# A change to a kernel

A Trainium2 kernel in raw Bass. Each change is traced through the code before it is run; then its result is given, and at the end why.

## The inputs

From the reference program:

~~~python
D_MODEL = 1024
BATCH = 1
SEQ = 256
DEPTH = 2
DEC_BATCH = 8
DEC_SEQ = 8
PAST_LEN = 256
PAGE_SIZE = 128
N_A_LAYERS = DEPTH // 2
N_B_LAYERS = DEPTH - N_A_LAYERS
A_HEADS = 8
A_DV = D_MODEL // A_HEADS
A_DK = A_DV // 2
A_HK = A_HEADS * A_DK
A_HV = A_HEADS * A_DV
A_PROJ = 2 * A_HK + 2 * A_HV + 2 * A_HEADS
MLSTM_CHUNK = 64
B_HEADS = 8
B_HD = D_MODEL // B_HEADS
B_HW = B_HEADS * B_HD
MOBA_BLOCK = 256
MOBA_TOPK = 3
PROMPT_Q_BLOCK = 16
D_FF = 2816
EPS = 1e-6
kernel_name = "yoco_mlstm_moba_macaron_step"
F32 = jnp.float32
_drawn_inputs = setup_inputs
def setup_inputs(seed: int = 0) -> dict:
    key = jax.random.key(seed)
    ks = jax.random.split(key, 24)
    n_pages = PAST_LEN // PAGE_SIZE
    n_pool = (DEC_BATCH * n_pages * 5) // 4
    nrm = jax.random.normal
    x_prompt = nrm(ks[0], (BATCH, SEQ, D_MODEL), F32)
    x_sample = nrm(ks[1], (DEC_BATCH, DEC_SEQ, D_MODEL), F32)
    state_c = 0.1 * nrm(ks[2], (N_A_LAYERS, DEC_BATCH, A_HEADS, A_DK, A_DV), F32)
    state_n = 0.1 * nrm(ks[3], (N_A_LAYERS, DEC_BATCH, A_HEADS, A_DK), F32)
    state_m = 0.5 * nrm(ks[4], (N_A_LAYERS, DEC_BATCH, A_HEADS), F32)
    cache_k = nrm(ks[5], (n_pool, PAGE_SIZE, B_HEADS, B_HD), F32)
    cache_v = nrm(ks[6], (n_pool, PAGE_SIZE, B_HEADS, B_HD), F32)
    page_table = jax.random.permutation(ks[7], n_pool)[:DEC_BATCH * n_pages].reshape(DEC_BATCH, n_pages).astype(jnp.int32)
    g_norm = 1.0 + 0.02 * nrm(ks[8], (DEPTH, 3, D_MODEL), F32)
    w_ffn_in = nrm(ks[9], (DEPTH, 2, D_MODEL, 2 * D_FF), F32) * D_MODEL ** -0.5
    w_ffn_out = nrm(ks[10], (DEPTH, 2, D_FF, D_MODEL), F32) * D_FF ** -0.5
    w_in_a = nrm(ks[11], (N_A_LAYERS, D_MODEL, A_PROJ), F32) * D_MODEL ** -0.5
    b_gate_a = jnp.concatenate([0.1 * nrm(ks[12], (N_A_LAYERS, A_HEADS), F32),
                                3.0 + 0.1 * nrm(ks[13], (N_A_LAYERS, A_HEADS), F32)], axis=-1)
    g_head_a = 1.0 + 0.02 * nrm(ks[14], (N_A_LAYERS, A_HV), F32)
    w_out_a = nrm(ks[15], (N_A_LAYERS, A_HV, D_MODEL), F32) * A_HV ** -0.5
    g_kv = 1.0 + 0.02 * nrm(ks[16], (D_MODEL,), F32)
    w_kv = nrm(ks[17], (D_MODEL, 2 * B_HW), F32) * D_MODEL ** -0.5
    w_q_b = nrm(ks[18], (N_B_LAYERS, D_MODEL, B_HW), F32) * D_MODEL ** -0.5
    w_out_b = nrm(ks[19], (N_B_LAYERS, B_HW, D_MODEL), F32) * B_HW ** -0.5
    g_final = 1.0 + 0.02 * nrm(ks[20], (D_MODEL,), F32)
    return {"x_prompt": x_prompt, "x_sample": x_sample, "state_c": state_c, "state_n": state_n,
            "state_m": state_m, "cache_k": cache_k, "cache_v": cache_v, "page_table": page_table,
            "g_norm": g_norm, "w_ffn_in": w_ffn_in, "w_ffn_out": w_ffn_out, "w_in_a": w_in_a,
            "b_gate_a": b_gate_a, "g_head_a": g_head_a, "w_out_a": w_out_a, "g_kv": g_kv,
            "w_kv": w_kv, "w_q_b": w_q_b, "w_out_b": w_out_b, "g_final": g_final}
def setup_inputs(seed=0):
    import zlib
    import numpy as np
    out = dict(_drawn_inputs(seed))
    spreads = {}
    factors = {'g_head_a': 5.491, 'g_kv': 8.074, 'g_final': 8.649}
    for name, (base, spread) in spreads.items():
        noise = np.random.default_rng([zlib.crc32(name.encode()), seed]).standard_normal(out[name].shape)
        drawn = base * np.exp(spread * noise) if base else spread * noise
        out[name] = __import__('jax').numpy.asarray(drawn.astype(out[name].dtype))
    for name, factor in factors.items():
        out[name] = (out[name] * factor).astype(out[name].dtype)
    return out
~~~

## The kernel

This version passes the check below. Parts that the changes do not touch are left out, as marked.

~~~python
from contextlib import ExitStack
import concourse.bass as bass
from concourse import mybir
D = 1024
KT = D // 128
TP, NB, TS = 256, 8, 8
NS = NB * TS
T = TP + NS
FF = 2816
FK = FF // 128
HALF = FK // 2
H = 8
DK, DV = 64, 128
HP = H // 2
PAST, PAGE = 256, 128
# ... lines 16 to 21 left out
QKV_UNITS, O_UNITS = 8, 4
C_ID, C_ONE, C_CAP, C_ND, C_NDS, C_BM, C_SL, C_B4 = 0, 128, 256, 704, 1088, 1376, 1384, 1392
C_COLS = 1396
QB, SLOT, RB = 4, 32, 160
R_HALF, R_MUL, R_NEG, R_DEL, R_M0 = 0, 256, 576, 896, 904
R_COLS = 1224
P_G, P_HEAD, P_BI, P_BF = 0, 64, 72, 73
P_COLS = 74
N_A0, N_A1, N_A2, N_KV, N_B0, N_B1, N_B2, N_FIN = range(8)
# ... lines 31 to 34 left out
        self.eng, self.sem, self.n = eng, sem, 0
# ... lines 36 to 39 left out
def trunk_program(nc, w_in, w_out, w_a, w_oa, w_kv, w_q, w_ob, w_gate, x_in, par_in, con_in, row_in,
# ... lines 41 to 46 left out
    with ctx:
        def sb(name, shape, dt=f32, where=ctx):
            return where.enter_context(nc.sbuf_tensor(name, shape, dt))
        def sem(name):
            return ctx.enter_context(nc.semaphore(name))
# ... lines 52 to 57 left out
        rms = sb("rms", [128, T])
        norm_room = sb("norm_room", [128, 4 * T])
        root, sqsum = norm_room[:, 0:T], norm_room[:, T:2 * T]
        sq = norm_room[:, 2 * T:4 * T].rearrange("p (s t) -> p s t", s=2)
# ... lines 62 to 72 left out
        par = sb("par", [128, P_COLS])
        wg = sb("wg", [128, KT, 40])
        epsc = sb("epsc", [128, 1])
        pages = sb("pages", [1, NB * NPG], i32)
        mhalf = sb("mhalf", [128, 3])
        rcol = sb("rcol", [128, 3])
        with ExitStack() as ov:
            with ExitStack() as own:
# ... lines 81 to 101 left out
                c0 = sb("c0", [128, 2, 4, DV + 1], f32, own)
                cn = sb("cn", [128, 4, DV + 1], f32, own)
# ... lines 104 to 124 left out
        ident, ones = con[:, C_ID:C_ID + 128], con[:, C_ONE:C_ONE + 128]
        spread_ident = ident.rearrange("p (a x) -> p a x", a=4)[:, :, 0:2 * TS]
        bank = [ctx.enter_context(nc.psum_tensor(f"bank{i}", [128, 512], f32)) for i in range(8)]
# ... lines 128 to 156 left out
        x_ready = sem("x_chunk_ready")
        hh_done = sem("h_hi_done")
        hl_done = sem("h_lo_done")
        sq_done = sem("squares_done")
        sum_done = sem("square_sum_done")
        ssq_done = sem("square_total_done")
        root_done = sem("root_done")
        rms_done = sem("rms_done")
        s_dve = sem("vector_steps")
# ... lines 166 to 172 stand in the diff
        gates_mm = sem("gates_multiplied")
        wgg_done = sem("gate_weights_scaled")
        abs_done = sem("gate_abs_done")
        ln_done = sem("gate_log_done")
        dm_done = sem("m0_minus_m_done")
        mt_done = sem("m_rows_done")
# ... lines 179 to 190 left out
        rcol_root = sem("token_roots_done")
        rcol_done = sem("token_factors_done")
# ... lines 193 to 210 left out
        c0_load = [sem("state_c_loaded0"), sem("state_c_loaded1")]
# ... lines 212 to 214 left out
        cn_done = sem("sample_state_done")
        cn_out = sem("sample_state_stored")
# ... lines 217 to 248 left out
        U_A = at; at += QKV_UNITS + O_UNITS
        U_OA = at; at += 4
# ... lines 251 to 260 left out
        V_LAST = (U_A + 3, U_A + 5, U_KV + 5, U_KV + 7)
        P_A = FK
        P_OA = P_A + 4
        P_KV = P_OA + FK
        P_Q = P_KV + 4 + FK
        P_OB = P_Q + 4
        P_FFN = [0, P_OA, P_KV + 4, P_OB]
# ... lines 268 to 273 stand in the diff
            return raw[:, 0, 512 * q:512 * q + 512].rearrange("p (c k x) -> p c k x", c=2, k=2)
        sq_room = k_all
        block = ctx.enter_context(nc.Block())
        def cached_at(r):
            return r - U_OB - 1 + EARLY if U_OB < r <= U_OB + RING_CACHE else None
        def unit_at(r):
            return r if r <= U_OB else r - RING_CACHE
# ... lines 281 to 289 left out
        def _(sp):
            def slot_free(r):
                before = r - RAW
                if before >= 0 and cached_at(before) is None:
                    sp.wait_ge(lo_done, unit_at(before) + 1)
                elif before >= 0:
                    sp.wait_ge(kv_used, cached_at(before) + 1)
            def load(r, src, w):
                slot_free(r)
                sp.dma_start(raw[:, r % RAW, 0:w], src).then_inc(loaded[r % RAW], 16)
            def ffn(f):
                base = raw_of(U_FFN[f])
                for k in range(RAW):
                    if f == 0 and k == 0:
                        for q in range(4):
                            sp.dma_start(raw[:, 0, 512 * q:512 * q + 512], w_in[0, 0][:, 512 * q:512 * q + 512]
                                         ).then_inc(w0_piece[q] if q < 3 else loaded[0], 16)
                            if q == 0:
                                sp.dma_start(par[:, :], par_in).then_inc(s_par, 16)
                            sp.dma_start(x[:, 2 * q:2 * q + 2, :], x_in[:, 2 * q:2 * q + 2, :]).then_inc(s_x[q], 16)
                        continue
                    if f == 0 and k == 1:
                        half = PAIR // 2
                        sp.dma_start(raw[:, 1, 0:half], w_in[0, 1][:, 0:half]).then_inc(w1_half, 16)
                        sp.dma_start(raw[:, 1, half:PAIR], w_in[0, 1][:, half:PAIR]).then_inc(loaded[1], 16)
                        continue
                    load(base + k, w_in[f, k], PAIR)
                    if f == 0 and k == 2:
                        sp.dma_start(con[:, :], con_in).then_inc(s_con, 16)
                        sp.dma_start(row[:, :], row_in).then_inc(s_con, 16)
                        sp.dma_start(wg[:, :, :], w_gate).then_inc(s_con, 16)
                        sp.dma_start(pages[:, :], pt_in).then_inc(s_pg, 16)
                with sp.Fori(0, (FK - RAW) // RAW) as i:
                    for j in range(RAW):
                        sp.wait_ge(lo_done, i * RAW + (U_FFN[f] + j + 1))
                        sp.dma_start(raw[:, (base + j) % RAW, 0:PAIR],
# ... lines 326 to 332 left out
            for k in range(QKV_UNITS + O_UNITS):
                load(U_A + k, w_a[k], PAIR)
            for k in range(4):
                load(U_OA + k, w_oa[k], PAIR)
# ... lines 337 to 343 left out
            sp.wait_ge(s_pg, 16)
            def page_of(c, j):
                at = NPG * (c % NB) + j
                page = sp.value_load(pages[0:1, at:at + 1], min_val=0, max_val=kc_in.shape[0] - 1)
                return (kc_in if c < NB else vc_in)[bass.ds(page, 1), :, :].rearrange("a p c -> p (a c)")
            def load_cache(c):
                r = raw_of_cache(c)
                slot_free(r)
                for j in range(NPG):
                    sp.dma_start(raw[:, r % RAW, j * 1024:j * 1024 + 1024], page_of(c, j)
                                 ).then_inc(loaded[r % RAW], 16)
            sp.wait_ge(unit_done, U_Q)
            def load_early(c, j):
                sp.dma_start(early_keys[c][j], page_of(c, j)).then_inc(early_loaded[c], 16)
            load_early(0, 0)
            load_early(0, 1)
            load_early(1, 0)
            load_cache(EARLY)
            sp.wait_ge(rms_done, 5)
            load_early(1, 1)
            for c in range(EARLY + 1, CACHE):
                load_cache(c)
# ... lines 366 to 375 stand in the diff
        @block.tensor
        def _(pe):
            def passes(out, wh, wl, mh, ml, first, last):
                pe.matmul(out, wh, mh, start=first, stop=False)
                pe.matmul(out, wh, ml, start=False, stop=False)
                return pe.matmul(out, wl, mh, start=False, stop=last)
            def chunk(out, s, c):
                for kt in range(KT):
                    mm = chunk_part(out, s, c, kt)
                return mm
# ... lines 386 to 389 left out
            def split_at_kt(count):
                return lambda kt: pe.wait_ge(hl_done, count + kt + 1)
            def pair_unit(n, p, n_at, p_at, h_wait=None, between=None, added=None, last_of_h=False):
                pe.wait_ge(lo_done, n + 1)
                if added:
                    pe.wait_ge(x_ready, added)
# ... lines 396 to 401 left out
                else:
                    for kt in range(KT):
# ... lines 404 to 407 left out
                        for c in range(2):
                            mm = chunk_part(bank[b + c][:, 0:T], n_at % 2, c, kt)
                        if last_of_h and kt < KT - 1:
                            mm.then_inc(h_free, 1)
                    mm.then_inc(unit_done, 1)
# ... lines 413 to 419 left out
            def total(j):
                if j == 0:
                    pe.wait_ge(sum_first, 1)
                    pe.wait_ge(s_con, 48)
                else:
                    pe.wait_ge(sum_done, KT * j)
                    pe.wait_ge(root_done, j)
                if j in (1, 3):
                    token_totals()
                pe.matmul(bank[6][:, 0:T], ones, sqsum[:, :], start=True, stop=True).then_inc(ssq_done, 1)
            def first_units():
# ... lines 431 to 433 left out
                for kt in range(KT):
# ... lines 435 to 439 left out
                    for c in range(2):
                        mm = chunk_part(bank[c][:, 0:T], 0, c, kt)
                mm.then_inc(unit_done, 1)
# ... lines 443 to 453 left out
            def ffn(f, h_wait, between, behind=None, values=0):
# ... lines 455 to 466 left out
                def out_chunk(m, m_at, wait_hidden):
                    out = bank[4 + m_at % 2][:, 0:T]
                    if m_at >= 2:
                        pe.wait_ge(x_ready, m + (XB[f] - 1))
                    for part in range(2):
                        pe.wait_ge(lo_done, m * 2 + (u + FK + part + 1))
                        s = (u + FK + part) % 2
                        for kt in range(HALF):
# ... lines 475 to 477 left out
                            mm = passes(out, w_hi[:, s, kt * 128:kt * 128 + 128],
                                        w_lo[:, s, kt * 128:kt * 128 + 128],
                                        f_hi[:, g, :], f_lo[:, g, :], g == 0, g == FK - 1)
                        mm.then_inc(unit_done, 1)
# ... lines 482 to 507 left out
            def value_unit(n, half, outs, last_of_h=False, sample_wait=None):
                pe.wait_ge(lo_done, n + 1)
                ks = range(4 * half, 4 * half + 4)
                if last_of_h and half:
                    for kt in ks:
                        for t in range(3):
                            mm = value_tile(n % 2, kt, t, outs[t])
                            if t < 2 and kt == KT - 1:
                                mm.then_inc(v_mm, 1)
                            if t == 1 and kt < KT - 1:
                                mm.then_inc(h_free, 1)
                else:
                    for t in range(3):
                        if t == 2 and sample_wait:
                            sample_wait()
                        for kt in ks:
                            mm = value_tile(n % 2, kt, t, outs[t])
# ... lines 525 to 530 left out
            def gates():
                total(1)
                pe.wait_ge(wgg_done, KT)
                for kt in range(KT):
                    mm = pe.matmul(bank[7][0:40, 0:T], wg[:, kt, :], x[:, kt, :],
                                   start=(kt == 0), stop=(kt == KT - 1))
                mm.then_inc(gates_mm, 1)
            def turn_rows():
# ... lines 539 to 543 left out
                for a in range(4):
                    at = TP + 2 * TS * a
                    mm = pe.matmul(bank[6][SLOT * a:SLOT * a + SLOT, 384:392], rows[:, at:at + SLOT],
# ... lines 547 to 549 left out
                for half in range(2):
                    mm = pe.matmul(bank[7][:, 0:32], row[:, R_HALF + 128 * half:R_HALF + 128 * half + 128],
# ... lines 552 to 554 left out
            def turn_keys(t):
# ... lines 556 to 560 left out
                for hp in range(HP):
                    mm = pe.transpose(bank[6 + t % 2][0:w, hp * 128:hp * 128 + 128],
# ... lines 563 to 582 left out
            def scores_of_two(h):
# ... lines 584 to 591 left out
                for keys, queries, at in ((slice(0, 128), slice(0, 256), 0), (slice(128, 256), slice(128, 256), 256),
                                          (slice(256, 384), slice(256, 320), 384)):
                    w = queries.stop - queries.start
                    for g in range(2):
                        r = slice(64 * g, 64 * g + 64)
                        mm = pe.matmul(score_bank[g][:, at:at + w], kT[r, hp, keys], qT[r, hp, queries],
                                       start=True, stop=True)
                mm.then_inc(head_s, 1)
            def head_outputs(h):
                W = DV + 1
# ... lines 602 to 616 left out
                for a in range(4):
                    at = 384 + 2 * TS * a
                    mm = pe.matmul(o[SLOT * a:SLOT * a + SLOT, 2 * W:3 * W], pmat[:, at:at + SLOT], v_tok[:, 2, h, :],
# ... lines 620 to 624 left out
                if h % 2 == 0:
                    for t in range(2):
                        for a in range(4):
                            pe.matmul(bank[2][32 * a:32 * a + 32, 0:DV + 1], kw[:, t, h * 64 + 32 * a:h * 64 + 32 * a + 32],
                                      v_tok[:, t, h + a // 2, :], start=(t == 0), stop=(t == 1),
                                      skip_group_check=True)
            def sample_states(h):
                pe.wait_ge(kwm_done, h + 1)
                for a in range(2):
                    for g in range(2):
                        r = slice(32 * g, 32 * g + 32)
                        mm = pe.matmul(state_part[2 * g + a], kwm[r, h % 2, 2 * a:2 * a + 2, :].rearrange("t b d -> t (b d)"),
# ... lines 637 to 689 left out
            units(U_KV, P_KV, 0, 1, h_wait=split_at_kt(4 * KT), between=lambda: total(3))
            pe.wait_ge(x_ready, 3 * KT)
            units(U_KV, P_KV, 1, 4)
            pe.wait_ge(hs_done, 4)
            pe.wait_ge(root_done, 4)
            pe.wait_ge(rcol_root, 2)
# ... lines 696 to 701 left out
            units(U_Q, P_Q, 0, 1, h_wait=split_at_kt(6 * KT), between=lambda: total(4))
# ... lines 703 to 709 left out
            def prompt_turn(h):
# ... lines 711 to 713 left out
                for i in range(3):
                    mm = pe.transpose(bank[6][:, i * 128:i * 128 + 128],
                                      pp[:, h % 2, i * 128:i * 128 + 128], ident)
                mm.then_inc(pr_t, 1)
# ... lines 718 to 729 left out
            def cache_scores(b):
# ... lines 731 to 735 left out
                for g in range(2):
                    out = bank[2 * g + b // 4]
                    if b < EARLY:
                        for j in range(NPG):
                            for k in range(QB):
                                c = (QB * g + k) * 128
                                mm = pe.matmul(out[SLOT * k:SLOT * k + SLOT, j * PAGE:j * PAGE + PAGE],
                                               q_spread[:, QB * g + k, b // 4, own], early_keys[b][j][:, c:c + 128],
                                               start=False, stop=(b % 4 == 3), skip_group_check=True)
                    else:
                        keys = raw[:, raw_of_cache(b) % RAW, :].rearrange("p (j h k) -> p j h k", j=NPG, h=H)
                        for k in range(QB):
                            mm = pe.matmul(out[SLOT * k:SLOT * k + SLOT, 0:PAST], q_spread[:, QB * g + k, b // 4, own],
                                           keys[:, :, QB * g + k, :], start=False, stop=(b % 4 == 3),
                                           skip_group_check=True)
                mm.then_inc(kv_used, 1)
            def turn_probs(i):
# ... lines 753 to 757 left out
                pe.transpose(bank[r][0:w, 256:384], ss[:, r, PAST + SLOT - w:PAST + SLOT], ident).then_inc(sm_t, 1)
            def cache_outputs(b):
# ... lines 760 to 770 left out
                for g in range(2):
                    r = 2 * g + q
                    for pg in range(NPG):
                        for k in range(QB):
                            v = pg * 1024 + (QB * g + k) * 128
                            mm = pe.matmul(outs[g][SLOT * k:SLOT * k + SLOT, :],
                                           p_spread[:, pg, r, k, own], raw[:, raw_at % RAW, v:v + 128],
                                           start=False, stop=(b % 4 == 3 and pg == 1), skip_group_check=True)
                    if g == 0 and b == NB - 1:
                        mm.then_inc(sm_og, 1)
                mm.then_inc(kv_used, 1)
            def turn_early_outputs():
                pe.wait_ge(sm_oc, 2)
                for g in range(2):
                    mm = pe.transpose(bank[4][:, g * 128:g * 128 + 128], o_rows[:, 2 * g, :], ident)
                mm.then_inc(sm_ot, 1)
            def turn_late_outputs(g):
# ... lines 788 to 793 left out
                pe.transpose(bank[5 - g][:, 0:128], o_rows[:, 2 * g + 1, :], ident).then_inc(sm_ot, 1)
            pe.wait_ge(pair_free, P_Q + 3)
            pe.wait_ge(x_ready, 4 * KT)
# ... lines 797 to 822 left out
                    if h == 5:
                        turn_early_outputs()
            turn_late_outputs(0)
            turn_late_outputs(1)
            prompt_outputs(H - 1)
            def attended_at_kt(kt):
                pe.wait_ge(pr_lo, kt + 1)
# ... lines 830 to 836 stand in the diff
            def split(n, n_at, r_val):
                for part in range(2):
                    split_half(n, n_at, r_val, part)
            def split_half(n, n_at, r_val, part):
                w = width(n_at) // 2
                if part == 0:
                    sc.wait_ge(loaded[raw_of(n_at) % RAW], r_val)
                    if n_at >= 2:
                        sc.wait_ge(unit_done, n - 1)
                sc.activation(w_hi[:, n_at % 2, part * w:part * w + w],
                              raw[:, raw_of(n_at) % RAW, part * w:part * w + w], ACT.Copy).then_inc(hi_done, 1)
# ... lines 848 to 850 left out
            def update(j, m, norm, xr):
                sc.wait_ge(*xr)
                if norm is not None:
                    h_split(m, norm)
                square(j, m)
            def square(j, m):
                c = KT * (j - 1) + m
                if c >= 2:
                    sc.wait_ge(sum_done, c - 1)
                sc.activation(sq[:, m % 2, :], x[:, m, :], ACT.Square).then_inc(sq_done, 1)
            def h_split(m, norm):
                sc.activation(h_hi[:, m, :], x[:, m, :], ACT.Copy,
                              scale=par[:, P_G + KT * norm + m:P_G + KT * norm + m + 1]).then_inc(hh_done, 1)
            def root_of(j):
                sc.wait_ge(ssq_done, j + 1)
                if j >= 1:
                    sc.wait_ge(rms_done, j)
                sc.activation(root[:, :], bank[6][:, 0:T], ACT.Sqrt, bias=epsc[:, 0:1], scale=1.0 / D
                              ).then_inc(root_done, 1)
                if j in (1, 3):
                    sc.activation(rcol[:, :], bank[6][:, 320:323], ACT.Sqrt, bias=epsc[:, 0:1], scale=1.0 / D
                                  ).then_inc(rcol_root, 1)
            def hidden(f, k, k_at):
# ... lines 874 to 879 left out
                sc.activation(dst, up[:, k_at % 2, :], ACT.Copy).then_inc(hid_hi, 1)
            def ffn(f, j_out, norm, post, xbase):
# ... lines 882 to 886 left out
                        split(i * 4 + n, n, i * 16 + loads_after(raw_of(n)))
                        hidden(f, i * 4 + (j - 1), j - 1)
                split_at(u + FK)
                hidden(f, FK - 2, FK - 2)
                split_at(u + FK + 1)
                hidden(f, FK - 1, FK - 1)
                split_at(u + FK + 2)
# ... lines 894 to 899 stand in the diff
            sc.wait_ge(s_par, 16)
            for q in range(4):
                if q < 3:
                    sc.wait_ge(w0_piece[q], 16)
                else:
                    sc.wait_ge(loaded[0], 16)
                sc.activation(piece(w_hi[:, 0, :], q), raw_piece(q), ACT.Copy
# ... lines 907 to 911 left out
            def first_post():
                half = PAIR // 2
                sc.wait_ge(w1_half, 16)
                sc.activation(w_hi[:, 1, 0:half], raw[:, 1, 0:half], ACT.Copy).then_inc(hi_done, 1)
                sc.wait_ge(loaded[1], 16)
                sc.activation(w_hi[:, 1, half:PAIR], raw[:, 1, half:PAIR], ACT.Copy).then_inc(hi_done, 1)
                for i in range(2):
                    sc.activation(sq_room[:, 4 * i:4 * i + 4, :], x[:, 4 * i:4 * i + 4, :], ACT.Square
# ... lines 920 to 922 left out
                root_of(0)
# ... lines 924 to 931 left out
                for i in range(2):
                    sc.activation(sel[32 * i:32 * i + 8, :, :],
                                  ident[0:8, 0:8].unsqueeze(2).to_broadcast([8, H, 128]), ACT.Copy).then_inc(sel_done, 1)
            ffn(0, 1, N_A1, first_post, 0)
            def gather_samples(count):
                sc.wait_ge(hl_done, count)
                for i, part in enumerate((h_hi, h_lo)):
                    sc.activation(hs[:, :, 64 * i:64 * i + 64], part[:, :, TP:T].bitcast(f32), ACT.Copy
                                  ).then_inc(hs_done, 1)
            def keep_prompt_values(i):
                sc.wait_ge(rcol_done, i // 2 + 1)
                for t in range(2):
                    sc.wait_ge(v_mm, 2 * i + t + 1)
                    sc.activation(v_tok[:, t, 4 * (i % 2):4 * (i % 2) + 4, 0:DV],
                                  V_BANKS[i][t].rearrange("p (h d) -> p h d", h=4), ACT.Copy,
                                  scale=rcol[:, t:t + 1]).then_inc(v_kept, 1)
            def lower_sample_values(i):
# ... lines 949 to 951 left out
                sc.activation(v_part, V_BANKS[i][2][64:128, :], ACT.Copy, scale=rcol[64:128, 2:3]).then_inc(v_half, 1)
            def tanh(c):
                sc.wait_ge(o_kept, c + 1)
                sc.activation(og[:, c, :], og[:, c, :], ACT.Tanh, scale=0.5).then_inc(tanh_done, 1)
# ... lines 956 to 962 left out
            sc.activation(fa[:, :], fa[:, :], ACT.Ln, bias=1.0).then_inc(ln_done, 1)
# ... lines 964 to 969 left out
            sc.activation(rows[96:104, 0:T], mt[:, :], ACT.Exp, scale=-1.0).then_inc(rows_b, 1)
# ... lines 971 to 973 left out
            sc.activation(neg_hl[0:8, :], neg[:, :], ACT.Copy).then_inc(neg_hi, 1)
# ... lines 975 to 985 left out
            sc.activation(cols[:, 2, 96:104], bank[6][:, 384:392], ACT.Copy).then_inc(cols_done, 1)
# ... lines 987 to 990 left out
            def decay(h):
                sc.wait_ge(d_done, h + 1)
                sc.wait_ge(qm_done, 2 * h + 2)
                sc.activation(dmat[:, 128:256], bank[4][:, 128:256], ACT.Exp, bias=cols[:, 0, h:h + 1]).then_inc(w_done, 1)
                for part in (slice(0, 128), slice(256, 448)):
                    sc.activation(dmat[:, part], dmat[:, part], ACT.Exp).then_inc(w_done, 1)
            def head_squares(h):
# ... lines 998 to 1000 left out
                sc.activation(den[:, :].unsqueeze(2),
                              bank[6][:, 0:3 * (DV + 1)].rearrange("p (t d) -> p t d", t=3)[:, :, DV:DV + 1],
                              ACT.Square).then_inc(ssq_h, 1)
                for t in range(3):
                    sc.activation(junk[:, t, :], bank[6][:, t * (DV + 1):t * (DV + 1) + DV], ACT.Square,
                                  accum_out=ssqh[:, t:t + 1]).then_inc(ssq_h, 1)
            def prompt_state(h):
# ... lines 1008 to 1010 left out
                sc.activation(cpn[:, :], bank[2][:, 0:DV + 1], ACT.Copy).then_inc(cp_done, 1)
            def head_scale(h):
# ... lines 1013 to 1015 left out
                for t in range(3):
                    sc.activation(ot[:, t, :], bank[6][:, t * (DV + 1):t * (DV + 1) + DV], ACT.Copy,
                                  scale=scl[:, t:t + 1]).then_inc(ot_done, 1)
            def z_split(h):
                sc.wait_ge(z_done, h + 1)
                sc.wait_ge(half_gain, 1)
                sc.activation(h_hi[:, h, :], og[:, h, :], ACT.Copy, scale=par[:, P_HEAD + h:P_HEAD + h + 1]
                              ).then_inc(hh_done, 1)
            decay(0)
            split_at(U_A + 9)
            tanh(0)
            for h in range(H):
# ... lines 1028 to 1030 left out
                if h + 1 < H:
                    decay(h + 1)
                    for k, part in HALVES.get(h, ()):
                        split_half(U_A + k, U_A + k, loads_after(U_A + k), part)
                    head_scale(h)
                    if h + 2 == H:
                        sc.wait_ge(unit_done, U_OA)
# ... lines 1038 to 1051 stand in the diff
                    update(2, 2 * k + c, None, (x_ready, KT + 2 * k + c + 1))
                if k < 2:
                    split_at(U_OA + 3 + k)
            def resplit(norm, n, x_last, stage):
                for m in range(KT):
                    if m < KT - 1:
                        sc.wait_ge(h_free, (KT - 1) * stage + m + 1)
                    else:
                        sc.wait_ge(unit_done, n + 1)
                    if m == KT - 2:
                        sc.wait_ge(x_ready, x_last)
                    h_split(m, norm)
            def after_oa():
                resplit(N_A2, U_OA + 3, 2 * KT, 0)
# ... lines 1066 to 1068 left out
                root_of(2)
                sc.wait_ge(s_out, 16)
                sc.wait_ge(cn_out, 16 * H)
# ... lines 1072 to 1074 left out
            update(3, KT - 1, N_KV, (x_ready, 3 * KT))
            root_of(3)
# ... lines 1077 to 1090 left out
            update(4, KT - 1, N_B1, (x_ready, 4 * KT))
# ... lines 1092 to 1102 left out
            def prompt_copy(h):
# ... lines 1104 to 1106 left out
                sc.activation(pt[:, h % 2, :], bank[6][:, 0:384], ACT.Copy).then_inc(pr_tc, 1)
            def prompt_hi(h):
                sc.wait_ge(pr_o, h + 1)
                sc.activation(h_hi[:, h, 0:TP], bank[7][:, 0:TP], ACT.Copy).then_inc(pr_hi, 1)
# ... lines 1111 to 1118 left out
            def early_hi():
                sc.wait_ge(sm_ot, 1)
                sc.activation(h_hi[:, :, TP:TP + SLOT], bank[4][:, 0:256].rearrange("p (h x) -> p h x", h=H),
                              ACT.Copy).then_inc(sm_hi, 1)
            def late_hi(g):
                sc.wait_ge(sm_ot, g + 2)
                sc.activation(h_hi[:, 4 * g:4 * g + 4, TP + SLOT:T],
                              bank[5 - g][:, 0:128].rearrange("p (h x) -> p h x", h=QB),
                              ACT.Copy).then_inc(sm_hi, 1)
# ... lines 1128 to 1151 left out
            for k in range(3):
                split_at(U_OB + 2 + k)
                for c in range(2):
                    update(5, 2 * k + c, None, (x_ready, 4 * KT + 2 * k + c + 1))
            def after_ob():
                resplit(N_B2, U_OB + 3, 5 * KT, 2)
                square(5, 6)
                square(5, 7)
# ... lines 1160 to 1167 stand in the diff
            def split(n, n_at):
                split_half(n, n_at, 0)
                split_half(n, n_at, 1)
            def split_half(n, n_at, part):
                w = width(n_at) // 2
                c = slice(part * w, part * w + w)
                ve.wait_ge(hi_done, n * 2 + (part + 1))
                ins = ve.tensor_tensor(w_lo[:, n_at % 2, c], raw[:, raw_of(n_at) % RAW, c],
                                       w_hi[:, n_at % 2, c].bitcast(f32), ALU.subtract)
                if part:
                    ins.then_inc(lo_done, 1)
# ... lines 1179 to 1181 left out
            def h_lo_of(m, norm, count):
                ve.wait_ge(hh_done, count)
                ve.scalar_tensor_tensor(out=h_lo[:, m, :], in0=x[:, m, :],
                                        scalar=par[:, P_G + KT * norm + m:P_G + KT * norm + m + 1],
                                        in1=h_hi[:, m, :].bitcast(f32), op0=ALU.mult, op1=ALU.subtract
                                        ).then_inc(hl_done, 1)
            def rms_of(j):
                ve.wait_ge(root_done, j + 1)
                ve.reciprocal(rms[:, :], root[:, :]).then_inc(rms_done, 1)
                if j in (1, 3):
                    ve.wait_ge(rcol_root, j // 2 + 1)
                    ve.reciprocal(rcol[:, :], rcol[:, :]).then_inc(rcol_done, 1)
                ve.wait_ge(rms_done, j + 1)
            def scaled(f, k, k_at, p):
                b = 4 if f == 0 and isinstance(k, int) and k == 2 else 2 * ((P_FFN[f] + k_at) % 2)
                ve.wait_ge(unit_done, k + (U_FFN[f] + 1))
                ve.tensor_tensor(gate[:, k_at % 2, :], bank[b][:, 0:T], rms[:, :], ALU.mult).then_inc(gate_ready, 1)
                ve.tensor_tensor(up[:, k_at % 2, :], bank[b + 1][:, 0:T], rms[:, :], ALU.mult).then_inc(pair_free, 1)
            def hidden(f, k, k_at):
# ... lines 1201 to 1203 left out
                ve.tensor_tensor(up[:, k_at % 2, :], up[:, k_at % 2, :], act[:, k_at % 2, :], ALU.mult
# ... lines 1205 to 1211 left out
            def add_out(f, m):
                ve.wait_ge(unit_done, U_FFN[f] + FK + 2 * m + 2)
                ve.scalar_tensor_tensor(out=x[:, m, :], in0=bank[4 + m % 2][:, 0:T], scalar=0.5,
                                        in1=x[:, m, :], op0=ALU.mult, op1=ALU.add).then_inc(x_ready, 1)
            def add_pair(u, p, k):
                ve.wait_ge(unit_done, u + k + 1)
                b = 2 * ((p + k) % 2)
                for c in range(2):
                    ve.tensor_tensor(x[:, 2 * k + c, :], bank[b + c][:, 0:T], x[:, 2 * k + c, :], ALU.add
                                     ).then_inc(x_ready, 1)
# ... lines 1222 to 1282 left out
            def project(k):
                b = 2 * ((P_A + k) % 2)
                ve.wait_ge(unit_done, U_A + k + 1)
# ... lines 1286 to 1294 left out
            def keep_sample_values(i):
                ve.wait_ge(unit_done, V_LAST[i] + 1)
                ve.wait_ge(v_half, i + 1)
                ve.wait_ge(rcol_done, i // 2 + 1)
                ve.scalar_tensor_tensor(out=v_tok[0:NS, 2, 4 * (i % 2):4 * (i % 2) + 4, 0:DV],
                                        in0=V_BANKS[i][2][0:NS, :].rearrange("p (h d) -> p h d", h=4),
                                        scalar=rcol[0:NS, 2:3], in1=v_part.rearrange("p (h d) -> p h d", h=4),
                                        op0=ALU.mult, op1=ALU.add).then_inc(v_sum, 1)
            def keep_gate(c):
                if c % 2:
                    ve.wait_ge(unit_done, U_A + QKV_UNITS + c // 2 + 1)
                else:
                    ve.wait_ge(o_even, c // 2 + 1)
                ve.tensor_tensor(og[:, c, :], bank[0][:, 0:T], rms[:, :], ALU.mult).then_inc(o_kept, 1)
# ... lines 1309 to 1317 left out
            ve.scalar_tensor_tensor(out=fa[:, :], in0=fz[:, :], scalar=-1.0, in1=fz[:, :],
                                    op0=ALU.mult, op1=ALU.max).then_inc(abs_done, 1)
# ... lines 1320 to 1383 left out
            def spread_queries(h):
                hp, r = h // 2, slice(64 * (h % 2), 64 * (h % 2) + 64)
                for half in range(2):
                    ve.tensor_tensor(
# ... lines 1388 to 1390 left out
                        ALU.mult).then_inc(qm_done, 1)
# ... lines 1392 to 1398 left out
            def weights(h):
                ve.wait_ge(head_s, h // 2 + 1)
                ve.wait_ge(w_done, 3 * h + 3)
                ve.tensor_tensor(pmat[:, 0:448], score_bank[h % 2][:, 0:448], dmat[:, :], ALU.mult).then_inc(p_done, 1)
            def variances(h):
                ve.wait_ge(ssq_h, 4 * h + 4)
                chain.link(ve.scalar_tensor_tensor(out=den[:, :].unsqueeze(2), in0=den[:, :].unsqueeze(2), scalar=EPS,
                                                   in1=least[:, :, h:h + 1], op0=ALU.mult, op1=ALU.max))
                ve.scalar_tensor_tensor(out=var[:, :], in0=ssqh[:, :], scalar=1.0 / DV, in1=den[:, :],
                                        op0=ALU.mult, op1=ALU.add).then_inc(s_in, 1)
            def states(h):
                ve.wait_ge(head_st, h + 1)
                ve.wait_ge(cp_done, h // 2 + 1)
                if h >= 1:
                    ve.wait_ge(cn_out, 16 * h)
                for a in range(4):
                    ins = ve.scalar_tensor_tensor(
                        out=cn[:, a, :], in0=c0[:, h % 2, a, :], scalar=acb[:, a, h:h + 1],
                        in1=state_part[a], op0=ALU.mult, op1=ALU.add)
                ins.then_inc(cn_done, 1)
            def gated(h):
                ve.wait_ge(ot_tr, h + 1)
                ve.wait_ge(tanh_done, h + 1)
                ve.scalar_tensor_tensor(out=og[:, h, :], in0=og[:, h, :], scalar=1.0, in1=bank[3][:, 0:T],
                                        op0=ALU.add, op1=ALU.mult).then_inc(z_done, 1)
            def z_split(h):
                ve.wait_ge(hh_done, 2 * KT + h + 1)
                ve.wait_ge(half_gain, 1)
                ve.scalar_tensor_tensor(out=h_lo[:, h, :], in0=og[:, h, :], scalar=par[:, P_HEAD + h:P_HEAD + h + 1],
                                        in1=h_hi[:, h, :].bitcast(f32), op0=ALU.mult, op1=ALU.subtract
                                        ).then_inc(hl_done, 1)
# ... lines 1430 to 1433 left out
            split_at(U_A + 9)
# ... lines 1435 to 1437 left out
            for h in range(H):
                if h + 1 < H:
                    decay(h + 1)
                    spread_queries(h + 1)
                ve.wait_ge(head_o, h + 1)
                if h + 1 < H:
# ... lines 1444 to 1454 stand in the diff
                    for k, part in HALVES.get(h, ()):
                        split_half(U_A + k, U_A + k, part)
                    keep_gate(h + 1)
                    if h + 2 == H:
                        z_split(0)
                    gated(h)
                    if h + 2 == H:
                        z_split(1)
                else:
# ... lines 1464 to 1472 stand in the diff
            split_at(U_OA + 3)
            add_pair(U_OA, P_OA, 2)
            split_at(U_OA + 4)
            def after_oa():
                for m in range(KT):
                    if m == KT - 2:
                        add_pair(U_OA, P_OA, 3)
                    h_lo_of(m, N_A2, 3 * KT + m + 1)
                split_at(U_FFN[1] + 1)
                rms_of(2)
                ve.wait_ge(s_out, 16)
                ve.wait_ge(cn_out, 16 * H)
                ve.wait_ge(cp_out_s, 16 * H // 2)
            ffn(1, N_KV, 4 * KT, after_oa)
            def kv_post(k):
                b = 2 * ((P_KV + k) % 2)
                ve.wait_ge(unit_done, U_KV + k + 1)
                for c in range(2):
                    ins = ve.tensor_tensor(k_all[:, 2 * k + c, :], bank[b + c][:, 0:T], rms[:, :], ALU.mult)
# ... lines 1492 to 1495 left out
            rms_of(3)
# ... lines 1497 to 1534 left out
            def prompt_bias(h):
# ... lines 1536 to 1538 left out
                ve.scalar_tensor_tensor(out=pp[:, h % 2, :], in0=con[:, C_ND:C_ND + 384], scalar=SLOPE[h],
                                        in1=bank[5][:, 0:384], op0=ALU.mult, op1=ALU.add).then_inc(pr_b, 1)
# ... lines 1541 to 1562 left out
            def spread_probs(i):
# ... lines 1564 to 1571 left out
                ve.reciprocal(sst[:, 2, r:r + 1], sst[:, 1, r:r + 1]).then_inc(sm_r, 1)
            def last_rows():
                ve.wait_ge(kv_used, 2 * NB)
                ve.wait_ge(sm_r, 4)
                ve.tensor_scalar(o_rows[:, 3, :], bank[2][:, 0:DV], sst[:, 2, 3:4], None, ALU.mult
# ... lines 1577 to 1607 left out
                split_at(U_OB + 2 + k)
            def after_ob():
                for m in range(KT):
                    if m == KT - 2:
                        add_pair(U_OB, P_OB, 3)
                    h_lo_of(m, N_B2, 7 * KT + m + 1)
                split_at(U_FFN[3] + 1)
# ... lines 1615 to 1629 stand in the diff
                        gp.wait_ge(ssq_done, j)
                        gp.tensor_copy(sqsum[:, :], sq[:, m % 2, :]).then_inc(sum_done, 1)
                    else:
                        gp.wait_ge(sum_done, c)
                        gp.tensor_tensor(sqsum[:, :], sqsum[:, :], sq[:, m % 2, :], ALU.add).then_inc(sum_done, 1)
            gp.memset(epsc[:, :], EPS).then_inc(s_set, 1)
            gp.memset(sel[:, :, :].bitcast(f32), 0.0).then_inc(sel_set, 1)
            gp.memset(mhalf[:, :], -0.5).then_inc(s_set, 1)
            gp.memset(v_tok[:, :, :, DV:DV + 1], 1.0).then_inc(s_set, 1)
            gp.memset(v_tok[:, 2, :, 0:DV], 0.0).then_inc(s_set, 1)
            gp.wait_ge(s_set, 4)
            add_squares(1)
            gp.wait_ge(unit_done, U_A)
            gp.memset(neg_hl[:, :].bitcast(f32), 0.0)
            gp.memset(rows[:, T:T + 2 * TS], 1.0)
            gp.memset(rows[:, 0:T], 0.0).then_inc(zero_done, 1)
            gp.memset(kT[:, :, T:384], 0.0).then_inc(zero_done, 1)
            gp.memset(cols[:, 2, :], 1.0).then_inc(zero_done, 1)
            gp.memset(pmat[:, 448:512], 0.0)
            gp.memset(qm[:, :, :, :], 0.0).then_inc(zero_done, 1)
            for h in range(2):
                gp.dma_start(c0[:, h, :, :], c0_in[h]).then_inc(c0_load[h], 16)
            gp.wait_ge(mo_done, 2)
            gp.dma_start(m_out, mo[:, :]).then_inc(s_out, 16)
# ... lines 1654 to 1666 stand in the diff
            gp.wait_ge(v_sum, 4)
            gp.dma_start(k_out, k_all[:, :, :]).then_inc(s_out, 16)
            gp.dma_start(v_out, v_tok[:, :, :, 0:DV]).then_inc(s_out, 16)
            add_squares(4)
            gp.wait_ge(unit_done, U_Q)
            gp.memset(q_spread[:, :, :, :], 0.0).then_inc(spread_set, 1)
# ... lines 1673 to 1679 stand in the diff
    p = np.arange(128)[:, None]
    con[:, C_ID:C_ID + 128] = np.eye(128)
    con[:, C_ONE:C_ONE + 128] = 1.0
    s, t = p, np.arange(256)[None, :]
    con[:, C_CAP:C_CAP + 256] = np.where(s <= t, 0.0, -BIG)
    con[:, C_CAP + 256:C_CAP + 384] = np.where(s <= t[:, :128], 0.0, -BIG)
# ... lines 1686 to 1706 left out
def _pair_units(w, first, second):
# ... lines 1708 to 1710 left out
    for u, (i, j) in enumerate(zip(first, second)):
# ... lines 1712 to 1721 left out
def kernel(**inputs):
# ... lines 1723 to 1735 left out
    par = np.zeros((128, P_COLS), np.float32)
# ... lines 1737 to 1746 left out
    c0 = np.empty((H, 2, DK, 4, DV + 1), np.float32)
    c0[..., 0:DV] = a["state_c"][0].reshape(4, 2, H, DK, DV).transpose(2, 1, 3, 0, 4)
    c0[..., DV] = a["state_n"][0].reshape(4, 2, H, DK).transpose(2, 1, 3, 0)
# ... lines 1750 to 1792 left out
~~~

## The check

Each version is built for the chip and then run in the instruction-level simulator with its race detector on. The run must end, and the outputs must be finite and agree with the reference within bounds. A version can fail by a data race, a semaphore race, a deadlock, NaN or inf, wrong values, a read of memory that it has not written, or a refusal by the build. The simulator fills memory that was never written with NaN and refuses most reads of bytes that still belong to an earlier tile.

## Change 1, to the kernel above

~~~diff
--- before.py
+++ after.py
@@ -166,7 +166,10 @@
         s_act = sem("scalar_steps")
         s_out = sem("outputs_stored")
         s_y = sem("y_stored")
-        y_done = sem("y_chunk_done")
+        y_done = sem("y_part_done")
+        y_gained = sem("y_chunk_times_gain")
+        y_factor = sem("y_factor_spread")
+        tok_first = sem("first_seven_token_totals")
         mo_done = sem("last_m_gathered")
         spread_set = sem("spread_zeros_set")
         cp_out_s = sem("prompt_state_stored")
@@ -268,6 +271,7 @@
         HALVES = {1: ((10, 0),), 2: ((10, 1),), 3: ((11, 0),), 4: ((11, 1),), 5: ((12, 0),), 6: ((12, 1),),
                   7: ((13, 0), (13, 1))}
         XB = [0, 2 * KT, 3 * KT, 5 * KT]
+        Y_PARTS = ((0, 2), (2, 4), (4, 6), (6, 7), (7, 8))
         def piece(t, q):
             return t.rearrange("p (c k x) -> p c k x", c=2, k=KT)[:, :, 2 * q:2 * q + 2, :]
         def raw_piece(q):
@@ -366,10 +370,10 @@
             for k in range(1, 4):
                 load(raw_of(U_OB + k), w_ob[k], PAIR)
             ffn(3)
-            for m in range(KT):
-                sp.wait_ge(y_done, m + 1)
-                sp.dma_start(y_out[:, m, :], x[:, m, :]).then_inc(s_y, 16)
-            sp.wait_ge(s_y, 16 * KT)
+            for i, (m, e) in enumerate(Y_PARTS):
+                sp.wait_ge(y_done, i + 1)
+                sp.dma_start(y_out[:, m:e, :], x[:, m:e, :]).then_inc(s_y, 16)
+            sp.wait_ge(s_y, 16 * len(Y_PARTS))
             sp.wait_ge(cn_out, 16 * H)
             sp.wait_ge(cp_out_s, 16 * H // 2)
             sp.wait_ge(s_out, 16 * 3)
@@ -830,7 +834,23 @@
                 pe.wait_ge(sm_lo, kt // 4 + 2)
             units_to_x(U_OB, P_OB, 4 * KT, 0, 4, attended_at_kt)
             ffn(3, split_at_kt(7 * KT), None, lambda: total(5))
-            total(6)
+            pe.wait_ge(sum_done, KT * 6 + 7)
+            pe.wait_ge(root_done, 6)
+            for t in range(3):
+                mm = pe.matmul(bank[6][:, 320 + t:321 + t], norm_room[:, T + 128 * t:T + 128 * t + 128], ones[:, 0:1],
+                               start=(t == 0), stop=False, skip_group_check=True)
+            mm.then_inc(tok_first, 1)
+            pe.wait_ge(sq_done, KT * 7)
+            for t in range(3):
+                mm = pe.matmul(bank[6][:, 320 + t:321 + t], norm_room[:, 2 * T + 128 * t:2 * T + 128 * t + 128],
+                               ones[:, 0:1], start=False, stop=True, skip_group_check=True)
+            mm.then_inc(ssq_done, 1)
+            pe.wait_ge(rcol_done, 3)
+            for t in range(3):
+                n = min(128, T - 128 * t)
+                mm = pe.matmul(bank[7][:, 128 * t:128 * t + n], rcol[0:n, t:t + 1].to_broadcast([n, 128]),
+                               ident[0:n, 0:n], start=True, stop=True)
+            mm.then_inc(y_factor, 1)
         @block.scalar
         def _(sc):
             chain = Chain(sc, s_act)
@@ -894,6 +914,9 @@
                 for m in range(1, KT):
                     split_at(u + FK + 2 * m + 1)
                     update(j_out, m - 1, norm, (x_ready, xbase + m))
+                    if f == 3 and m <= 6:
+                        sc.activation(x[:, m - 1, :], x[:, m - 1, :], ACT.Copy,
+                                      scale=par[:, P_G + KT * N_FIN + m - 1:P_G + KT * N_FIN + m]).then_inc(y_gained, 1)
                     split_at(u + FK + 2 * m + 2)
             sc.wait_ge(s_set, 1)
             sc.activation(root[:, 0:1], epsc[:, :], ACT.Sqrt)
@@ -1038,14 +1061,16 @@
                         z_split(0)
                         z_split(1)
                     tanh(h + 1)
+                    if h + 2 == H:
+                        z_split(2)
                 else:
-                    z_split(2)
-                    z_split(3)
+                    for g in range(3, 6):
+                        z_split(g)
                     head_scale(h)
-                    for g in range(4, H):
-                        z_split(g)
+                    z_split(6)
                     for k, part in HALVES.get(h, ()):
                         split_half(U_A + k, U_A + k, loads_after(U_A + k), part)
+                    z_split(7)
             split_at(U_OA + 2)
             for k in range(3):
                 for c in range(2):
@@ -1160,8 +1185,14 @@
                 split_at(U_FFN[3] + 1)
                 root_of(5)
             ffn(3, 6, None, after_ob, 5 * KT)
-            update(6, KT - 1, None, (x_ready, 6 * KT))
-            root_of(6)
+            sc.activation(rcol[:, 0:1], epsc[:, :], ACT.Sqrt)
+            sc.wait_ge(x_ready, 6 * KT)
+            sc.wait_ge(sum_done, KT * 6 + 7)
+            sc.wait_ge(tok_first, 1)
+            sc.activation(sq[:, 0, :], x[:, KT - 1, :], ACT.Square).then_inc(sq_done, 1)
+            sc.wait_ge(ssq_done, 7)
+            sc.activation(rcol[:, :], bank[6][:, 320:323], ACT.Sqrt, bias=epsc[:, 0:1], scale=1.0 / D
+                          ).then_inc(rcol_root, 1)
         @block.vector
         def _(ve):
             chain = Chain(ve, s_dve)
@@ -1444,11 +1475,12 @@
                     spread_keys(h + 1)
                 if h % 2 == 0:
                     weights(h + 1)
+                if h + 1 == H:
+                    z_split(2)
                 variances(h)
                 if h % 2 and h + 1 < H:
                     weights(h + 1)
                 if h + 1 == H:
-                    z_split(2)
                     z_split(3)
                 states(h)
                 if h + 1 < H:
@@ -1464,9 +1496,9 @@
                     for g in range(4, H - 1):
                         z_split(g)
                     gated(h)
+                    split_half(U_OA + 1, U_OA + 1, 0)
                     z_split(h)
-                    for k, part in HALVES.get(h, ()):
-                        split_half(U_A + k, U_A + k, part)
+                    split_half(U_OA + 1, U_OA + 1, 1)
             add_pair(U_OA, P_OA, 0)
             split_at(U_OA + 2)
             add_pair(U_OA, P_OA, 1)
@@ -1615,15 +1647,22 @@
                 rms_of(5)
             ffn(3, None, 0, after_ob)
             add_out(3, KT - 1)
-            rms_of(6)
-            for m in range(KT):
-                ve.scalar_tensor_tensor(out=x[:, m, :], in0=x[:, m, :],
-                                        scalar=par[:, P_G + KT * N_FIN + m:P_G + KT * N_FIN + m + 1],
-                                        in1=rms[:, :], op0=ALU.mult, op1=ALU.mult).then_inc(y_done, 1)
+            ve.wait_ge(rcol_root, 3)
+            ve.reciprocal(rcol[:, :], rcol[:, :]).then_inc(rcol_done, 1)
+            ve.wait_ge(y_factor, 1)
+            for m, e in Y_PARTS:
+                if e - m == 2:
+                    ve.wait_ge(y_gained, e)
+                    ve.tensor_tensor(x[:, m:e, :], x[:, m:e, :], bank[7][:, 0:T].unsqueeze(1).to_broadcast([128, 2, T]),
+                                     ALU.mult).then_inc(y_done, 1)
+                else:
+                    ve.scalar_tensor_tensor(out=x[:, m, :], in0=x[:, m, :],
+                                            scalar=par[:, P_G + KT * N_FIN + m:P_G + KT * N_FIN + m + 1],
+                                            in1=bank[7][:, 0:T], op0=ALU.mult, op1=ALU.mult).then_inc(y_done, 1)
         @block.gpsimd
         def _(gp):
-            def add_squares(j):
-                for m in range(KT):
+            def add_squares(j, count=KT):
+                for m in range(count):
                     c = KT * (j - 1) + m
                     gp.wait_ge(sq_done, c + 1)
                     if m == 0:
@@ -1654,13 +1693,13 @@
             for h in range(H):
                 gp.wait_ge(s_in, h + 1)
                 gp.tensor_tensor(scl[:, :], var[:, :], mhalf[:, :], ALU.pow).then_inc(s_pow, 1)
+                gp.wait_ge(cn_done, h + 1)
+                if h + 2 < H:
+                    gp.dma_start(c0[:, h % 2, :, :], c0_in[h + 2]).then_inc(c0_load[h % 2], 16)
+                gp.dma_start(cs_out[h], cn[:, :, :]).then_inc(cn_out, 16)
                 if h % 2 == 0:
                     gp.wait_ge(cp_done, h // 2 + 1)
                     gp.dma_start(cp_out[h:h + 2].rearrange("h d v -> (h d) v"), cpn[:, :]).then_inc(cp_out_s, 16)
-                gp.wait_ge(cn_done, h + 1)
-                gp.dma_start(cs_out[h], cn[:, :, :]).then_inc(cn_out, 16)
-                if h + 2 < H:
-                    gp.dma_start(c0[:, h % 2, :, :], c0_in[h + 2]).then_inc(c0_load[h % 2], 16)
             add_squares(2)
             add_squares(3)
             gp.wait_ge(v_kept, 8)
@@ -1673,7 +1712,7 @@
             gp.memset(p_spread[:, :, :, :, :], 0.0).then_inc(spread_set, 1)
             gp.memset(p_new[:, :, :], 0.0).then_inc(spread_set, 1)
             add_squares(5)
-            add_squares(6)
+            add_squares(6, KT - 1)
 def _constants():
     import numpy as np
     con = np.zeros((128, C_COLS), np.float32)
~~~

### Trace

1. Hunks in order.
- Semaphores: `y_done` renamed; `y_gained`, `y_factor`, `tok_first` added.
- `Y_PARTS`: five chunk ranges of x.
- Sync: five y stores instead of eight, waiting on `y_done` 1..5.
- Tensor: `total(6)` replaced by token totals into bank[6] columns 320..322 in two steps, then a spread of `rcol` into bank[7]. Waits: `sum_done`, `root_done`, `sq_done`, `rcol_done`.
- Scalar `ffn`: in-place gain on x chunks 0..5 for f == 3.
- Scalar head loop: `z_split(2)` earlier; 3..7 rearranged around `head_scale(7)` and the unit 13 split.
- Scalar tail: Sqrt preload into `rcol`, a square of x chunk 7 into sq slot 0, a root of bank[6][:, 320:323].
- Vector head loop: `z_split(2)` before `variances(7)`; the two halves of U_OA + 1 placed around `z_split(7)`.
- Vector tail: reciprocal of `rcol`, five products with bank[7].
- Gpsimd: `add_squares` takes a count; c0, cs and cp DMAs reordered; the last call is `add_squares(6, KT - 1)`.

2. Head loop, z_split order. Does `z_split(2)` on ACT at h = 6 wait for something later? It needs `z_done` 3, which is `gated(2)` in vector trip 2. At h = 7, `z_split(5)` needs `z_done` 6 and `z_split(6)` needs 7; those come from `gated(5)` and `gated(6)` in vector trips 5 and 6. Both engines keep the order 0..7, so vector's `hh_done` wait of 2 * KT + h + 1 still names the right split.

3. The unit 13 split. U_OA = U_A + 12, so U_A + 13 is U_OA + 1, the same unit under both names. ACT now splits both halves before `z_split(7)`; its wait is `unit_done` n - 1 = U_A + 12, meaning unit U_A + 11, an output-gate unit that does not consume `z_split(7)`. Vector does `gated(7)`, half 0 (`hi_done` from ACT, already issued), `z_split(7)`, then half 1. ACT's `z_split(7)` needs only `gated(7)`, which precedes half 0. No cycle.

4. Gpsimd DMAs. At h = 0 the order is `cn_done` 1, c0 load of head 2 into slot 0, cs store, `cp_done` 1, cp store. The c0 slot is read by `states(0)`, whose last instruction increments `cn_done`, so the overwrite is ordered after it. `states(1)` waits `cn_out` 16. Vector `states(0)` already waits `cp_done` 1, so the moved `cp_done` wait adds no dependency. At h = 7 there is no load and only the cs store. This is sound.

5. In-place gain. For f == 3, m = 1..6 scale chunks 0..5 after `update` has waited `x_ready` 5 * KT + m and squared the chunk on the same engine. `add_out` for the chunk finished before that. Chunks 6 and 7 are gained in the vector's last two operations. `y_gained` reaches 6, and the vector asks for 2, 4, 6. The counts agree.

6. Count of `sum_done`. The gpsimd code is `c = KT * (j - 1) + m`, with one `then_inc(sum_done, 1)` per m. Then add_squares(1) has c = 0..7 and ends at 8; add_squares(2) at 16; add_squares(5) has c = 32..39 and ends at 40. The last call with count 7 runs c = 40..46 and ends at 47. The tensor engine asks `pe.wait_ge(sum_done, KT * 6 + 7)` = 55.

7. Could eight further increments exist in unseen lines? The gpsimd body is printed whole, and its calls are 1, 2, 3, 4, 5, 6. The initial norm, j = 0, has its own semaphore: `total(0)` waits `sum_first`. If another engine had added eight to `sum_done` before, `total(1)` with its wait of KT * 1 = 8 would not have protected the read of `sqsum`, and gpsimd's own `gp.wait_ge(sum_done, c)` would be empty. The removed `total(6)` waited KT * 6 = 48, exactly 40 + 8. So 47 is the most this version reaches.

8. Cross-check with `sq_done`. `square(j, m)` uses the same c, and gpsimd waits `sq_done` c + 1. Groups 1..5 give 40, chunks 0..6 of group 6 give 47, and the new last square makes 48. The tensor engine asks `pe.wait_ge(sq_done, KT * 7)` = 56. That is eight too high too, so a second wait behind the first cannot be met either.

9. ACT at the tail: it waits `x_ready` 6 * KT = 48, which fits (8 chunks in each of six additions), then `sc.wait_ge(sum_done, KT * 6 + 7)` = 55. It stops there. The last square is never issued, so `sq_done` stays at 47. The vector engine waits `rcol_root` 3, but only `root_of(1)` and `root_of(3)` gave increments: 2. It stops. Sync waits `y_done` 1. It stops.

10. Is there a fault met before this point? Memory touched by the tail: `norm_room[:, T + 256:T + 384]` is columns 576..704, which crosses from `sqsum` (320..640) into sq slot 0 by 64 columns. Those columns hold written squares, and feed only rows 64..127 of the third column, which the spread drops since n = min(128, 320 - 256) = 64. ACT's slot 0 write waits `tok_first`. The range 2T + 256 .. 2T + 384 = 896..1024 likewise reaches slot 1, already written.

11. Bank[6] before the totals: ACT's `root_of(5)` is covered by `root_done` 6, given by roots 0..5. In the token totals the first matmul starts the group and clears the bank's written bits; columns 321 and 322 then overwrite, and the second trio accumulates. That agrees with the Trainium skill's PSUM page. The PE operations in question are never reached in any case.

12. The Sqrt preload writes `rcol[:, 0:1]`. The earlier readers of `rcol` are the value copies on ACT itself and, on vector, the reciprocals in `rms_of` and `keep_sample_values`, long finished before ffn 3 through the chain of `x_ready` increments. No race is seen before the stall.

13. Weighing. The reordered head loop, DMAs and gain close. The certain fault is the pair of targets 55 and 56 against reachable values 47 and 48, met on every schedule once ffn 3 ends. Tensor and scalar wait on `sum_done` 55 for ever, and vector and sync hang behind them. The forecast is a deadlock at the final norm.

Verdict before the run: it deadlocks (chance of passing: 3 in 100).

### Result

The version deadlocked.

~~~text
DeadlockException: Deadlock detected!
simulate(): machine quiescent with 6 timeline(s) still parked — deadlock:
  The program has branches, so an instruction said to be still to come may never run.
  Core 0: ACT is stuck at I-7339 (EventSemaphore, just before kernel.py:1192): square_sum_done (Sem139) is 47 and must be >= 55. Everything found on this core that adds to it has run; PL I-9405 (TensorTensor, kernel.py:1673) is the last in program order.
  Core 0: PE is stuck at I-5897 (EventSemaphore, just before kernel.py:840): square_sum_done (Sem139) is 47 and must be >= 55. Everything found on this core that adds to it has run; PL I-9405 (TensorTensor, kernel.py:1673) is the last in program order.
  Core 0: PL is stuck at I-9420 (EventSemaphore, just after kernel.py:1673): barrier_Pool_Activation_PE_DVE_SP_gather (Sem96) is 0 and must be >= 4. SP I-9417 (Drain) would add 1, but comes 8 instructions after I-985, where SP is stuck; 3 more instructions would add to it.
  Core 0: SP is stuck at I-985 (DMACopy, kernel.py:375): y_part_done (Sem147) is 0 and must be >= 1. DVE I-9184 (TensorTensor, kernel.py:1656) would add 1, but comes 2 instructions after I-9181, where DVE is stuck; 4 more instructions would add to it.
  Core 0: DVE is stuck at I-9181 (Reciprocal, kernel.py:1651): token_roots_done (Sem172) is 2 and must be >= 3. ACT I-7342 (Activation, kernel.py:1194) would add 1, but comes 2 instructions after I-7339, where ACT is stuck.
~~~

## Trying a fix

Steps 6, 8 and 9 found it: ACT and PE both need `square_sum_done` 55 at 47. The new waits must count group 6 from `KT * 5`: 47 on both engines, and 48 for the tensor engine's hidden `sq_done` wait of 56, written with the same slip.

~~~diff
--- before.py
+++ after.py
@@ -835,5 +835,5 @@
             units_to_x(U_OB, P_OB, 4 * KT, 0, 4, attended_at_kt)
             ffn(3, split_at_kt(7 * KT), None, lambda: total(5))
-            pe.wait_ge(sum_done, KT * 6 + 7)
+            pe.wait_ge(sum_done, KT * 5 + 7)
             pe.wait_ge(root_done, 6)
             for t in range(3):
@@ -841,5 +841,5 @@
                                start=(t == 0), stop=False, skip_group_check=True)
             mm.then_inc(tok_first, 1)
-            pe.wait_ge(sq_done, KT * 7)
+            pe.wait_ge(sq_done, KT * 6)
             for t in range(3):
                 mm = pe.matmul(bank[6][:, 320 + t:321 + t], norm_room[:, 2 * T + 128 * t:2 * T + 128 * t + 128],
@@ -1188,5 +1188,5 @@
             sc.activation(rcol[:, 0:1], epsc[:, :], ACT.Sqrt)
             sc.wait_ge(x_ready, 6 * KT)
-            sc.wait_ge(sum_done, KT * 6 + 7)
+            sc.wait_ge(sum_done, KT * 5 + 7)
             sc.wait_ge(tok_first, 1)
             sc.activation(sq[:, 0, :], x[:, KT - 1, :], ACT.Square).then_inc(sq_done, 1)
~~~

The three targets become the exact last counts: 47 sums, then 48 squares. The following counts also fit: `tok_first` 1, `ssq_done` 7, `rcol_root` 3, `rcol_done` 3. The remaining risk is that the tail now runs for the first time: accumulation in bank[6], the broadcast stationary operand, the products with bank[7]. Slot 0 is overwritten only after `sum_done` 47 and `tok_first`, so no race is expected and a pass is likely. Chance of passing: 90 in 100.

The patched version passed the check.

The pass confirms 47, 47 and 48 as reachable targets and lets the tail run to its end with outputs in bounds; the patched version was not run on a chip. The patch cures the fault: each wait names the last increment that it needs, with no extra order, and nothing of the change is given up. The `sq_done` target was not tested alone, but the printed counts bear it out.

## Why change 1 failed

The rule that decides the case is that a wait above the sum of all increments never ends. It comes from the code and the message. Before the change, `total(j)` asked for `KT * j`, where group j is already complete, so `total(6)` asked for 48. The new lines add the seven sums of group 6 to a product that already includes that group. The semaphore arithmetic is the same on a chip; the Trainium skill's page "Debugging Trainium Hangs" lists unsatisfiable semaphore waits as a cause of hangs.

The trace in hindsight. Step 6 decided it, and step 9 also named where DVE and SP stop; the message confirms both.

Step 7 rested partly on left-out lines, since the increments of `sum_first` are not printed; the message settles the doubt, as everything found that adds to `square_sum_done` has run. Step 8 assumed that the squares of the first norm do not add to `sq_done`, whose semaphore there is in a left-out line; the target of `KT * 6` in the patched version and its pass fit that. Steps 10 to 12 are consistent with the pass in the simulator.

To carry over. When a change replaces a helper call such as `total(6)` by open-coded waits, or shortens the last counted group, add up every increment of each semaphore and compare the sum with the new literal target, minding whether the group number starts at 0 or 1.
